# A change to a kernel

A Trainium2 kernel in raw Bass for eight cores. Each change is traced through the code before it is run; then its result is given, and at the end why.

## The inputs

From the reference program:

~~~python
D_MODEL = 1024
BATCH = 1
SEQ = 512
DEPTH = 1
N_MEM = 256
EPS = 1e-6
D_RNN = D_MODEL
LRU_BLOCKS = 8
LRU_BLOCK = D_RNN // LRU_BLOCKS
LRU_C = 8.0
CONV_W = 4
FOX_HEADS = 8
FOX_HEAD_DIM = D_MODEL // FOX_HEADS
D_FOX = FOX_HEADS * FOX_HEAD_DIM
Q_BLOCK = 128
MEM_HEADS = 4
MEM_HEAD_DIM = D_MODEL // MEM_HEADS
D_MEMATT = MEM_HEADS * MEM_HEAD_DIM
N_BRANCH = 3
D_FF = 4 * D_MODEL
OFF_LRU = 0
OFF_Q = OFF_LRU + D_RNN
OFF_K = OFF_Q + D_FOX
OFF_V = OFF_K + D_FOX
OFF_MQ = OFF_V + D_FOX
OFF_GATE = OFF_MQ + D_MEMATT
OFF_F = OFF_GATE + N_BRANCH * D_MODEL
N_IN = OFF_F + FOX_HEADS
kernel_name = 'hybrid_rglru_fox_memory_block'
_drawn_inputs = setup_inputs
def setup_inputs(seed: int = 0) -> dict:
    key = jax.random.key(seed)
    ks = jax.random.split(key, 26)
    f32 = jnp.float32
    def nrm(k, shape, fan_in):
        return jax.random.normal(k, shape, f32) * (fan_in ** -0.5)
    def gain(k):
        return 1.0 + 0.02 * jax.random.normal(k, (DEPTH, D_MODEL), f32)
    def small(k, shape):
        return 0.01 * jax.random.normal(k, shape, f32)
    a_c = jax.random.uniform(ks[8], (DEPTH, D_RNN), f32, minval=0.9, maxval=0.999)
    a0 = a_c ** (1.0 / LRU_C)
    lru_lambda = jnp.log(a0) - jnp.log1p(-a0)
    return {
        'x': jax.random.normal(ks[0], (BATCH, SEQ, D_MODEL), f32),
        'mem': jax.random.normal(ks[1], (BATCH, N_MEM, D_MODEL), f32),
        'g_mix_pre': gain(ks[2]),
        'w_in': nrm(ks[3], (DEPTH, D_MODEL, N_IN), D_MODEL),
        'conv_w': nrm(ks[4], (DEPTH, CONV_W, D_RNN), CONV_W),
        'conv_b': small(ks[5], (DEPTH, D_RNN)),
        'w_r': nrm(ks[6], (DEPTH, LRU_BLOCKS, LRU_BLOCK, LRU_BLOCK), LRU_BLOCK),
        'b_r': small(ks[7], (DEPTH, LRU_BLOCKS, LRU_BLOCK)),
        'w_i': nrm(ks[9], (DEPTH, LRU_BLOCKS, LRU_BLOCK, LRU_BLOCK), LRU_BLOCK),
        'b_i': small(ks[10], (DEPTH, LRU_BLOCKS, LRU_BLOCK)),
        'lru_lambda': lru_lambda,
        'b_f': jax.random.uniform(ks[11], (DEPTH, FOX_HEADS), f32, minval=1.0, maxval=6.0),
        'g_mem': gain(ks[12]),
        'w_mem_kv': nrm(ks[13], (DEPTH, D_MODEL, 2 * D_MEMATT), D_MODEL),
        'b_gate': small(ks[14], (DEPTH, N_BRANCH, D_MODEL)),
        'w_pa': nrm(ks[15], (DEPTH, D_RNN, D_MODEL), D_RNN),
        'w_pb': nrm(ks[16], (DEPTH, D_FOX, D_MODEL), D_FOX),
        'w_pc': nrm(ks[17], (DEPTH, D_MEMATT, D_MODEL), D_MEMATT),
        'w_o': nrm(ks[18], (DEPTH, D_MODEL, D_MODEL), D_MODEL),
        'g_mix_post': gain(ks[19]),
        'g_mlp_pre': gain(ks[20]),
        'w_up': nrm(ks[21], (DEPTH, D_MODEL, D_FF), D_MODEL),
        'w_down': nrm(ks[22], (DEPTH, D_FF, D_MODEL), D_FF),
        'g_mlp_post': gain(ks[23]),
    }
def setup_inputs(seed=0):
    import zlib
    import numpy as np
    out = dict(_drawn_inputs(seed))
    spreads = {}
    factors = {'g_mix_pre': 3.254,
     'b_r': 64.0,
     'b_i': 64.0,
     'g_mem': 8.0,
     'b_gate': 24.585,
     'g_mix_post': 10.343,
     'g_mlp_pre': 43.203,
     'g_mlp_post': 61.891,
     'conv_b': 8.0}
    for name, (base, spread) in spreads.items():
        noise = np.random.default_rng([zlib.crc32(name.encode()), seed]).standard_normal(out[name].shape)
        drawn = base * np.exp(spread * noise) if base else spread * noise
        out[name] = __import__('jax').numpy.asarray(drawn.astype(out[name].dtype))
    for name, factor in factors.items():
        out[name] = (out[name] * factor).astype(out[name].dtype)
    return out
~~~

## The kernel

This version passes the check below. Parts that the changes do not touch are left out, as marked.

~~~python
import itertools
from contextlib import ExitStack
import numpy as np
import concourse.bass as bass
import concourse.mybir as mybir
F32 = mybir.dt.float32
F32R = mybir.dt.float32r
ALU = mybir.AluOpType
ACT = mybir.ActivationFunctionType
AX = mybir.AxisListType
NCORES = 8
P = 128
T = 512
OWN = T // NCORES
RUN = OWN // 2
EARLY = T // 2
NT = T // P
D = 1024
KD = D // P
HALF = D // 2
NM = 256
MT = NM // P
HEADS = 8
# ... lines 24 to 31 left out
MEM_SCALE = float(D // MEM_HEADS) ** -0.5
MASKED = -1e30
LOG1P_TERMS = (1 / 15, 1 / 13, 1 / 11, 1 / 9, 1 / 7, 1 / 5, 1 / 3)
# ... lines 35 to 47 stand in the diff
STREAMED = [n for n, key in enumerate(SLOTS) if key[0] != "lru"]
STREAM_ROW = {n: j for j, n in enumerate(STREAMED)}
# ... lines 50 to 56 stand in the diff
        buffer[n] = min(free_at, key=lambda b: (free_at[b], b))
# ... lines 58 to 64 stand in the diff
LOAD_ORDER = sorted((n for n in range(len(SLOTS)) if n not in LRU_SLOTS[LRU_RAWS:]), key=lambda n: (SINCE[n], SLOTS[n] != ("lru", 0), n))
RAW_BUFS = 1 + max(BUFFER.values())
USES = {n: sum(BUFFER[m] == BUFFER[n] for m in BUFFER if m < n) + 1 for n in BUFFER}
GEMMS = ("q", "mq", "gc", "ga", "gb", "pa", "pc", "pb", "wo")
BANK = {g: n % 2 for n, g in enumerate(GEMMS)}
GATES, BRANCHES = ("gc", "ga", "gb"), ("pa", "pc", "pb")
# ... lines 71 to 75 left out
S_BANK = (4, 5, 6, 7)
S_HEADS = HEADS // 2
S_AT = (EARLY, EARLY + P, 0, P)
# ... lines 79 to 95 stand in the diff
    STEPS += [("forget", 0)] if _b == 0 else [("lru_gates", _b - 1)]
    STEPS += BESIDE_LRU[_b][:1]
    STEPS += [("soft", 0), ("split", 2)] if _b == 0 else []
    STEPS += [("roots", n) for n, batch in enumerate(SCAN_BATCHES) if batch[-1] == _b - 1]
    STEPS += BESIDE_LRU[_b][1:]
    STEPS += [("states", n) for n, batch in enumerate(SCAN_BATCHES) if batch[-1] == _b - 2]
# ... lines 102 to 117 stand in the diff
    STEPS += [("relu", _c)] + four(_next)[:1] + [("hidden", _c)] + four(_next)[1:]
STEPS += four("dn2") + four("dn3") + [("norm_out", 0), ("row_sum", 2)]
TURN_BANK = (4, 2, 6, 4, 2, 2)
X_TILE = (3, 1, 0, 2)
CW, CB, BR, BI, LAM = 0, 4, 5, 6, 7
N_COLS = LAM + 1
N_PARAMS = N_COLS * KD + KD * HEADS + NT * HEADS + NT + NCORES
class Link:
    def __init__(self, eng, sem):
        self.eng, self.sem, self.n = eng, sem, 0
# ... lines 128 to 131 left out
def build_program():
    nc = bass.Bass("TRN2", target_bir_lowering=False)
    dram = lambda name, shape: nc.dram_tensor(name, shape, F32, kind="ExternalInput").ap()
# ... lines 135 to 140 left out
    params_in = dram("params", [P, N_PARAMS])
    g_mix_in = dram("g_mix_cols", [P, D // RUN])
    spread_in = dram("spread_cols", [P, D // RUN + 6 * (HALF // RUN)])
    valid_row_in = dram("valid_row", [HEADS, T])
    y_out = nc.dram_tensor("y", [P, HALF], F32, kind="ExternalOutput").ap()
    ctx = ExitStack()
    with ctx:
# ... lines 148 to 150 left out
        def at(name, kib, shape, dt=F32):
            return nc.alloc_sbuf_tensor_at(name, [P] + shape, dt, offset=base + int(kib * KB))
        def sem(name):
# ... lines 154 to 160 stand in the diff
        lru_lo = [at(f"lru_lo{b}", kib, [D], F32R) for b, kib in enumerate(LRU_AT)]
        lru_hi = [at(f"lru_hi{b}", LRU_HI + 4 * b, [D], F32R) for b in range(2)]
        uT = at("uT", UT, [2, KD, T], F32R)
        u = at("u", U, [NT, D])
        own = at("own", OWNST, [KD, OWN])
# ... lines 166 to 169 left out
        nat = [at(f"nat{n}", NAT + 2 * n, [HALF]) for n in range(2)]
        mem_in = at("mem_in", F + 24, [MT, D])
        memT = at("memT", LRU_W, [2, KD, NM], F32R)
        mem_hl = at("mem_hl", LRU_W, [2, MT, D], F32R)
# ... lines 174 to 187 left out
        tri = at("tri", PR, [T])
        tri_r = at("tri_r", PR, [T], F32R)
        head_of = at("head_of", XCT + 2, [T])
        head_of_r = at("head_of_r", XCT + 2, [T], F32R)
        valid_row = at("valid_row", RR, [T])
# ... lines 193 to 198 left out
        gate = at("gate", GATE, [3, HALF])
        ya = at("ya", YA, [KD, OWN])
        yb = at("yb", YB, [KD, OWN])
# ... lines 202 to 208 stand in the diff
        x_own = at("x_own_sb", XC, [HALF])
# ... lines 210 to 221 stand in the diff
        causal = at("causal", CONST + 1.25, [OWN])
        params = at("params", CONST + 5.25, [N_PARAMS])
        ends = list(itertools.accumulate((0, N_COLS * KD, KD * HEADS, NT * HEADS, NT, NCORES)))
# ... lines 225 to 230 left out
        decay = at("decay", CONST + 4.1875, [NT, HEADS])
        decay_hl = at("decay_hl", CONST + 1.5, [2, NT, HEADS], F32R)
        slope = at("slope", CONST + 4.3125, [2, KD])
        stat = at("stat", CONST + 4.375, [4, 16])
        eps = stat[:, 0, 15:16]
        rows = at("rows", CONST + 4.625, [4, 8])
        ps = ctx.enter_context(nc.psum_tensor("ps", [P, 8, HALF], F32))
        landed = [sem(f"landed{b}") for b in range(RAW_BUFS)]
        lru_landed = [sem(f"lru_landed{b}") for b in range(LRU_RAWS)]
        lru_w_hi, lru_w_lo, lru_w_lo_first, slot_used = sem("lru_w_hi"), sem("lru_w_lo"), sem("lru_w_lo_first"), sem("slot_used")
        act_link, dve_link, pool_link = sem("act_link"), sem("dve_link"), sem("pool_link")
        rows_landed = [sem(f"rows_landed{n}") for n in range(NT + MT)]
        g_mix_landed, g_mix_ready, g_mem_ready, params_landed, spread_landed, bias_ready, late_ready = (
# ... lines 244 to 246 left out
        turned, turned_hi, turned_lo, own_ready = (
            sem("turned"), sem("turned_hi"), sem("turned_lo"), sem("own_ready"))
        nat_ready, nat_turned, nat_used = sem("nat_ready"), sem("nat_turned"), sem("nat_used")
# ... lines 250 to 256 left out
        mm_done, mm_ready = sem("mm_done"), sem("mm_ready")
# ... lines 258 to 260 left out
        scan_t, scan_a, scan_xa, scan_root, scan_in, scanned, ya_ready = (
            sem("scan_t"), sem("scan_a"), sem("scan_xa"), sem("scan_root"), sem("scan_in"), sem("scanned"), sem("ya_ready"))
        gate_in, gate_ready, merged_ready = sem("gate_in"), sem("gate_ready"), sem("merged_ready")
        fox_consts, tri_ready, valid_landed, c_done, c_ready = (
            sem("fox_consts"), sem("tri_ready"), sem("valid_landed"), sem("c_done"), sem("c_ready"))
        fox_q_done, fox_q_hi, fox_q_lo = sem("fox_q_done"), sem("fox_q_hi"), sem("fox_q_lo")
        fs_done, fs_max, fs_exp, fs_p = sem("fs_done"), sem("fs_max"), sem("fs_exp"), sem("fs_p")
        u_hl_hi, u_hl_lo, u_hl_lo_pool = sem("u_hl_hi"), sem("u_hl_lo"), sem("u_hl_lo_pool")
# ... lines 269 to 275 stand in the diff
        relued, hid_turned, hid_ready = sem("relued"), sem("hid_turned"), sem("hid_ready")
        y_ready, stored = sem("y_ready"), sem("stored")
        block = ctx.enter_context(nc.Block())
        def slot_landed(n):
            return landed[BUFFER[n]], 16 * USES[n]
# ... lines 281 to 283 left out
        def used(name, i):
            return slot_used, NUMBER[name, i] + 1
        halves = [slice(h * HALF // 2, (h + 1) * HALF // 2) for h in range(2)]
# ... lines 287 to 290 left out
        def turned_half(bank):
            return ps[:, bank, 0:2 * P].rearrange("p (j s n) -> p j s n", j=2, n=OWN)
        def chunks(t):
            return t.rearrange("p (s j) n -> p j s n", s=2)
# ... lines 295 to 308 left out
        def natural(t):
            return u[:, t].rearrange("p (k n) -> p k n", n=P)
        def split_rows(w, t):
            return uT[:, w, :, t * P:(t + 1) * P]
        @block.sync
        def _(sp):
            def load(n):
                name, i = SLOTS[n]
                if isinstance(SINCE[n], int):
                    sp.wait_ge(slot_used, SINCE[n] + 1)
                if name == "lru":
                    b = LRU_BUFFER[n]
                    sp.dma_start(lru_raw[b][:], lru_w[i]).then_inc(lru_landed[b], 16)
                    return
                b = BUFFER[n]
# ... lines 324 to 334 stand in the diff
                sp.dma_start(raw[b][:], stream[STREAM_ROW[n]]).then_inc(landed[b], 16)
            def window(n):
                sp.dma_start(u[:, X_TILE[n]], x_win[X_TILE[n]]).then_inc(rows_landed[n], 16)
# ... lines 338 to 341 left out
            sp.dma_start(wri_raw[:], wri_in.rearrange("p (h g n) -> p h g n", h=KD, g=2)).then_inc(wri_landed, 16)
            for n in LOAD_ORDER[5:10]:
                load(n)
            for t in range(MT):
# ... lines 346 to 354 stand in the diff
            link = Link(pool, pool_link)
            G.memset(ones[0:OWN + 1], 1.0).then_inc(consts_ready, 1)
            G.memset(eps, EPS).then_inc(eps_ready, 1)
# ... lines 358 to 362 left out
            for h in range(2):
                half = pair[:, h * OWN:(h + 1) * OWN]
# ... lines 365 to 370 left out
            for name, i in STEPS:
# ... lines 372 to 380 left out
                elif name == "mem_scores":
# ... lines 382 to 395 left out
                    for rows_at in (slice(0, 32), slice(32, OWN)):
# ... lines 397 to 399 left out
                        ins = G.affine_select(out=head, in_=head, compare_op=ALU.is_ge, fill=0.0,
                                              base=RUN - 1, pattern=[[0, 2], [-1, EARLY]], channel_multiplier=RUN)
                        if rows_at.start == 0:
# ... lines 403 to 413 stand in the diff
        def _(act):
            A = nc.scalar.activation
            link = Link(act, act_link)
            def split(b):
                act.wait_ge(*lru_slot_landed(b))
                if b >= 2:
                    act.wait_ge(*used("lru", b - 2))
                A(lru_hi[b % 2][:], lru_raw[b % LRU_RAWS][:], ACT.Copy).then_inc(lru_w_hi, 1)
            def norm(n):
# ... lines 423 to 433 left out
            def high(n):
# ... lines 435 to 439 left out
                elif n == NT:
                    act.wait_ge(*used("lru", KD - 1))
                dst = uT[:, 0, :, X_TILE[n] * P:(X_TILE[n] + 1) * P] if n < NT else memT[:, 0, :, (n - NT) * P:(n - NT + 1) * P]
                A(dst, src, ACT.Copy).then_inc(turned_hi, 1)
            def row_norm(n, src, ready, value):
                act.wait_ge(ready, value)
                A(ps[:, SQUARE_BANK], src, ACT.Square, accum_out=stat[:, 0, 8 + n:9 + n]).then_inc(r_sum, 1)
                act.wait_ge(r_total, n + 1)
# ... lines 448 to 455 stand in the diff
                    norm(i)
                elif name == "split":
                    split(i)
                elif name == "high_low":
                    high(i)
                elif name == "nat" and i != "yc":
                    n = NATS.index(i)
                    act.wait_ge(*used(i, 3))
                    A(nat[n % 2][:], ps[:, BANK[i]], ACT.Copy, scale=(FOX_SCALE, MEM_SCALE)[n]).then_inc(nat_ready, 1)
                elif name == "nat_turn":
                    n = NATS.index(i)
                    act.wait_ge(nat_turned, n + 1)
                    A(chunks((qT, mqT, yc)[n][:]), turned_view(NAT_BANK[n]), ACT.Copy).then_inc(nat_used, 1)
                elif name == "gate":
# ... lines 470 to 485 stand in the diff
                elif name == "forget":
                    act.wait_ge(f_done, 1)
                    A(f_row[0:2 * HEADS], ps[0:2 * HEADS, 6], ACT.Copy).then_inc(f_copied, 1)
                elif name == "soft":
# ... lines 490 to 492 left out
                    A(soft[:, 2], soft[:, 1], ACT.Exp, scale=-1.0).then_inc(soft_exp, 1)
# ... lines 494 to 547 left out
                elif name == "wk":
                    if i == 0:
                        act.wait_ge(*used("wmv", 3))
                    for h in (2 * i, 2 * i + 1):
                        act.wait_ge(*((slot_used, number + 1) if h % 2 else (fox_q_done, i + 1)))
                        A(by_head(fox_q[:, 0], h), head_rows(WK_BANK[h % 3]), ACT.Copy).then_inc(fox_q_hi, 1)
                elif name == "scores":
# ... lines 555 to 562 stand in the diff
                    A(turned_probs(0, i), turned_scores(i), ACT.Copy).then_inc(ft_hi, 1)
                elif name == "mix" and i % 2 == 0:
                    act.wait_ge(mix_done, i + 1)
                    A(mixed_rows(fox_mixed[:, i], "h s"), mixed_rows(ps[:, 4 + i % 4], "s h"), ACT.Copy).then_inc(mix_a, 1)
                elif name == "yb":
                    act.wait_ge(yb_turned, i + 1)
                    A(chunks(yb[:])[:, i], ps[:, S_BANK[i], HALF // 2:HALF // 2 + P].rearrange("p (s n) -> p s n", n=OWN),
                      ACT.Copy).then_inc(yb_ready, 1)
# ... lines 571 to 578 left out
        def _(dve):
            V = nc.vector
            link = Link(dve, dve_link)
            def low(hi_sem, value, dst, src, hi, lo_sem):
                dve.wait_ge(hi_sem, value)
                V.tensor_tensor(dst, src, hi.bitcast(F32), ALU.subtract).then_inc(lo_sem, 1)
            def norm(n):
                x = u[:, X_TILE[n]] if n < NT else mem_in[:, n - NT]
                gain, there, value = (g_mix_all, g_mix_ready, 1) if n < NT else (g_mem_all, g_mem_ready, 1)
# ... lines 588 to 594 left out
            def high_low(n):
                src = turned_bank(n)
                dst, t = (uT, X_TILE[n]) if n < NT else (memT, n - NT)
# ... lines 598 to 609 left out
            def spread(dst, columns):
                blocks = columns.shape[-1]
                return V.transpose(dst.rearrange("p (b n) -> p b n", n=RUN), columns.unsqueeze(2).broadcast_to([P, blocks, RUN]))
            def row_rstd(n):
                dve.wait_ge(r_std, n + 1)
                link(V.reciprocal(stat[:, 3, 8 + n:9 + n], stat[:, 2, 8 + n:9 + n]))
                return stat[:, 3, 8 + n:9 + n]
            def gate_sum(g):
                dve.wait_ge(*used(g, 3))
                dve.wait_ge(bias_ready, 3)
                b = GATES.index(g)
                V.tensor_tensor(gate[:, b], gate[:, b], ps[:, BANK[g]], ALU.add).then_inc(gate_in, 1)
            def branch_sum(g):
                b, out = GATES.index("g" + g[1]), ps[:, BANK[g]]
# ... lines 624 to 662 stand in the diff
                    ins = V.scalar_tensor_tensor(out=xc[b % 2][:, s:T], in0=ps[:, 4 + b % 2, 0:T - s],
                                                 scalar=cols[:, CW + CONV_W - 1 - s, b:b + 1], in1=xc[b % 2][:, s:T],
                                                 op0=ALU.mult, op1=ALU.add)
# ... lines 666 to 669 left out
            def scan(b):
# ... lines 671 to 674 left out
                V.tensor_tensor_scan(lru_t[s][:], lru_a[s][:], lru_x[s][:], 0.0, ALU.mult, ALU.add).then_inc(scanned, 1)
            for name, i in STEPS:
                number = NUMBER.get((name, i))
                if name == "norm":
                    norm(i)
# ... lines 680 to 685 stand in the diff
                    for n in range(3):
                        spread(gate[:, n], b_gate_cols[:, n]).then_inc(bias_ready, 1)
                elif name == "split" and i:
                    n = i % LRU_RAWS
                    low(lru_w_hi, i + 1, lru_lo[n][:], lru_raw[n][:], lru_hi[i % 2][:], lru_w_lo)
                elif name == "own":
                    dve.wait_ge(turned, i + 1)
# ... lines 693 to 765 left out
                elif name == "states":
                    for b in SCAN_BATCHES[i]:
                        scan(b)
                    for b in SCAN_BATCHES[i]:
                        dve.wait_ge(scanned, b + 1)
                        V.tensor_copy(ya[:, b].rearrange("p (s n) -> p s n", s=2), runs_of(lru_t[b % LRU_RING])).then_inc(ya_ready, 1)
                elif name == "mem_norms":
                    for t in range(MT):
                        norm(NT + t)
# ... lines 775 to 781 stand in the diff
                    dve.wait_ge(valid_landed, 16)
                    h = slice(0, HEADS)
                    V.tensor_scalar(valid_row[h], valid_row[h], -MASKED, MASKED, ALU.mult, ALU.add)
# ... lines 785 to 796 left out
                elif name == "scores":
                    dve.wait_ge(fs_done, i + 1)
                    keys = slice(0, S_KEYS[i])
                    link(V.reduce_max(rows[:, 0, 4 + i:5 + i], ps[:, S_BANK[i], keys], axis=AX.X))
                    V.tensor_scalar(rows[:, 1, 4 + i:5 + i], rows[:, 0, 4 + i:5 + i], -1.0, None, ALU.mult).then_inc(fs_max, 1)
# ... lines 802 to 809 stand in the diff
                    dve.wait_ge(mix_done, i + 1)
                    V.tensor_copy(mixed_rows(fox_mixed[:, i], "h s"), mixed_rows(ps[:, 4 + i % 4], "s h")).then_inc(mix_v, 1)
        @block.tensor
        def _(pe):
            mm = nc.tensor.matmul
# ... lines 815 to 833 left out
            def turn(n):
# ... lines 835 to 846 left out
                ins.then_inc(turned, 1)
            def fill(place):
                for _ in range(FILL[place]):
                    mm(ps[:, FILL_BANK, 0:P], ident[:], ident[:], start=True, stop=True)
            def rest():
                mm(ps[0:1, REST_BANK, 0:REST], ones[0:1, 0:1], ones[0:1, 0:REST], start=True, stop=True)
            def turn_blocks(src, bank, blocks):
                for n, j in enumerate(blocks):
# ... lines 855 to 864 stand in the diff
                number = NUMBER.get((name, i))
                if name == "wmv":
                    pe.wait_ge(*slot_landed(number))
                    pe.wait_ge(mm_ready, i + 1)
# ... lines 869 to 871 left out
                    for kk in range(2):
                        k = 2 * i + kk
                        for h in range(2):
                            for s in range(2):
                                c = kk * D + (2 * s + h) * NM
# ... lines 877 to 890 stand in the diff
                elif name == "nat_turn":
                    n = NATS.index(i)
                    pe.wait_ge(nat_ready, n + 1)
                    if n == 0:
                        pe.wait_ge(turned_lo, 3)
# ... lines 896 to 905 stand in the diff
                        pe.wait_ge(u2T_ready, i + 1)
                    elif c >= 2 and i == 0:
                        pe.wait_ge(relued, c - 1)
                    elif c == 0 and i == 2:
                        pe.wait_ge(mg_ready, 2)
                    half_gemm(number, u2T[:, 2 * i:2 * i + 2], UP_BANK[c], i == 0, i == 3)
                    rest()
                elif name in DOWNS:
                    c = DOWNS.index(name)
                    if i == 0:
                        pe.wait_ge(hid_ready, c + 1)
                    half_gemm(number, hidden[:, c, 2 * i:2 * i + 2], DN_BANK, c == 0 and i == 0, c == 3 and i == 3)
                    if (name, i) != ("dn3", 3):
                        rest()
                elif name == "hidden":
                    pe.wait_ge(relued, i + 1)
# ... lines 922 to 1008 left out
                elif name == "lru_gates":
# ... lines 1010 to 1015 left out
                    for g in range(2):
                        ins = mm(ps[:, 6 + g], wri_raw[:, i, g], xc[i % 2][:], start=True, stop=True)
                    ins.then_inc(ri_done, 1)
# ... lines 1019 to 1028 stand in the diff
                    pe.wait_ge(*slot_landed(number))
                    if i == 0:
# ... lines 1031 to 1038 stand in the diff
                            c = (h % 2) * D + k * P
                            ins = by_halves(WK_BANK[h % 3], k, raw[BUFFER[number]][:, c:c + P], qT[:, h], True, True)
                        ins.then_inc(slot_used if h % 2 else fox_q_done, 1)
                elif name == "scores":
                    if i == 0:
                        pe.wait_ge(c_ready, 1)
# ... lines 1045 to 1048 left out
                    dst, keys, c = ps[:, S_BANK[i], 0:S_KEYS[i]], slice(0, S_KEYS[i]), slice(S_AT[i], S_AT[i] + P)
# ... lines 1050 to 1057 left out
                elif name == "mix":
                    if i >= 4:
                        pe.wait_ge(mix_v if i % 2 else mix_a, (i - 4) // 2 + 1)
                    late, early, both = slice(EARLY, T), slice(0, EARLY), slice(0, T)
# ... lines 1062 to 1073 stand in the diff
                elif name == "row_sum":
                    pe.wait_ge(r_sum, i + 1)
# ... lines 1076 to 1083 stand in the diff
                    for h in range(2):
                        pe.wait_ge(u2_ready, h + 1)
                        turn_blocks(u2, U2_BANK[h], (2 * h, 2 * h + 1)).then_inc(u2_turned, 1)
# ... lines 1087 to 1092 left out
def kernel(**inputs):
# ... lines 1094 to 1124 left out
    for core in range(NCORES):
# ... lines 1126 to 1131 left out
        before = np.zeros(NCORES, np.float32)
        before[NCORES - core:] = 1
        in_maps.append({**same, "x_win": window.reshape(NT, P, D), "x_own": np.concatenate(np.split(mine, 2, axis=1)),
                        "params": np.concatenate(table + [valid.reshape(NT, P).T, np.tile(before, (P, 1))], axis=1),
                        "valid_row": np.tile(valid, (HEADS, 1))})
# ... lines 1137 to 1140 left out
~~~

## The check

Each version is built for the chip and then run in the instruction-level simulator with its race detector on. The run must end, and the outputs must be finite and agree with the reference within bounds. A version can fail by a data race, a semaphore race, a deadlock, NaN or inf, wrong values, a read of memory that it has not written, or a refusal by the build. The simulator fills memory that was never written with NaN and refuses most reads of bytes that still belong to an earlier tile.

## Change 1, to the kernel above

~~~diff
--- before.py
+++ after.py
@@ -35,13 +35,14 @@
 def four(name):
     return [(name, i) for i in range(4)]
 UPS, DOWNS = ("up0", "up1", "up2", "up3"), ("dn0", "dn1", "dn2", "dn3")
-BESIDE = four("q")[1:] + four("mq") + four("gc") + four("ga")
+BESIDE = four("q")[2:] + four("mq") + four("gc") + four("ga")
 BESIDE_LRU = [BESIDE[max(2 * b - 1, 0):2 * b + 1] for b in range(KD)]
-SLOTS = four("q")[:1]
+SLOTS = four("q")[:2]
 for _b in range(KD):
     SLOTS += [("lru", _b)] + BESIDE_LRU[_b]
 SLOTS += [("gb", 0), ("wmk", 0), ("gb", 1), ("wmk", 1), ("gb", 2), ("wmk", 2), ("gb", 3), ("wmk", 3)] + four("pa")
-SLOTS += four("wmv") + four("wk")[:2] + four("pc")[:1] + four("wk")[2:] + four("pc")[1:] + four("wv") + four("pb") + four("wo")
+SLOTS += four("wmv") + four("wk")[:2] + four("pc")[:1] + four("wk")[2:] + four("pc")[1:] + four("wv")
+SLOTS += [(g, i) for g in ("pb", "wo") for i in (0, 2, 1, 3)]
 SLOTS += four("up0") + four("up1") + four("up2") + four("dn0") + four("up3") + four("dn1") + four("dn2") + four("dn3")
 NUMBER = {key: n for n, key in enumerate(SLOTS)}
 LRU_SLOTS = [n for n, key in enumerate(SLOTS) if key[0] == "lru"]
@@ -50,7 +51,8 @@
 FREE_AT_FIRST = -1.0
 LATE_BUFFERS = {8: NUMBER["wmv", 1] + 0.5, 9: NUMBER["wmv", 1] + 0.5, 10: NUMBER["pc", 2] + 0.5, 11: NUMBER["pc", 2] + 0.5,
                 12: NUMBER["pc", 2] + 0.5, 13: NUMBER["pc", 3] + 0.5, 14: NUMBER["pc", 3] + 0.5, 15: NUMBER["pc", 3] + 0.5,
-                16: NUMBER["wv", 3] + 0.5, 17: NUMBER["wv", 3] + 0.5}
+                16: NUMBER["wv", 3] + 0.5, 17: NUMBER["wv", 3] + 0.5,
+                18: NUMBER["pc", 3] + 0.25, 19: NUMBER["pc", 3] + 0.25, 20: NUMBER["pc", 3] + 0.5}
 def assign(numbers, free_at):
     buffer, since = {}, {}
     for n in numbers:
@@ -58,7 +60,7 @@
         since[n] = free_at[buffer[n]]
         free_at[buffer[n]] = n
     return buffer, since
-BUFFER, SINCE = assign(STREAMED, {b: LATE_BUFFERS.get(b, FREE_AT_FIRST) for b in range(18)})
+BUFFER, SINCE = assign(STREAMED, {b: LATE_BUFFERS.get(b, FREE_AT_FIRST) for b in range(21)})
 LRU_RAWS = 3
 LRU_BUFFER, LRU_SINCE = assign(LRU_SLOTS, {b: FREE_AT_FIRST for b in range(LRU_RAWS)})
 SINCE.update(LRU_SINCE)
@@ -79,17 +81,20 @@
 S_KEYS = (T, T, EARLY, EARLY)
 S_AFTER_WK = (4, 8, 8, 8)
 MG_BANK = (2, 3)
+PB_BANK = (1, 4)
+DECAY_BANK = 6
 U2_BANK = (4, 5)
 UP_BANK = (2, 3, 2, 3)
 HID_BANK = (4, 5, 4, 5)
 DN_BANK = 1
 SUM_BANK, SQUARE_BANK = 6, 7
 FILL_BANK, REST_BANK, REST = 1, 0, 32
-FILL = {"start": 16, 1: 4, 2: 4, 3: 8, "post": 2, "first_sum": 9, "second_sum": 4, "turned": 4}
+FILL = {"start": 16, 1: 4, 2: 4, 3: 8, "post": 2, "first_sum": 9, "turned": 4}
 SCAN_BATCHES = ((0, 1), (2, 3), (4, 5), (6, 7))
 LRU_RING = 4
-STEPS = [("gain", 0), ("norm", 0), ("norm", 1), ("turn", 0), ("own", 0), ("norm", 2), ("turn", 1), ("own", 1), ("high_low", 0), ("norm", 3)]
-STEPS += [("turn", 2), ("high_low", 1), ("turn", 3), ("split", 0), ("q", 0), ("high_low", 2), ("high_low", 3), ("params", 0), ("split", 1), ("spread", 0)]
+STEPS = [("gain", 0), ("norm", 0), ("norm", 1), ("turn", 0), ("own", 0), ("params_load", 0), ("norm", 2), ("turn", 1), ("own", 1)]
+STEPS += [("high_low", 0), ("norm", 3), ("turn", 2), ("high_low", 1), ("q", 0), ("turn", 3), ("split", 0), ("q", 1), ("high_low", 2)]
+STEPS += [("high_low", 3), ("params", 0), ("split", 1), ("spread", 0)]
 for _b in range(KD):
     STEPS += [("lru", _b)] + {2: [("nat_turn", "q")], 4: [("nat_turn", "mq")]}.get(_b, [])
     STEPS += [("split", _b + 2)] if 0 < _b < KD - 2 else []
@@ -102,16 +107,16 @@
     STEPS += {1: [("nat", "q")], 2: [("mem_norms", 0)], 3: [("nat", "mq")], 5: [("gate", "gc")],
               7: [("gate", "ga")]}.get(_b, [])
 STEPS += [("turn", 4), ("high_low", 4), ("lru_gates", KD - 1), ("gb", 0), ("wmk", 0), ("mem_q", 0), ("turn", 5), ("roots", 3), ("gb", 1)]
-STEPS += [("wmk", 1), ("mem_q", 1), ("high_low", 5), ("gb", 2), ("wmk", 2), ("states", 3), ("gb", 3), ("wmk", 3), ("mem_q", 2), ("mem_q", 3)]
-STEPS += [("pa", 0), ("mem_scores", 0)] + four("pa")[1:3] + [("mem_hl", 0), ("mem_hl", 1), ("tri", 0), ("mem_turn", 0), ("pa", 3)]
-STEPS += [("branch", "pa"), ("gate", "gb"), ("mask", 0), ("mem_mix", 0), ("mem_mix", 1), ("wmv", 0), ("mem_mix", 2), ("wmv", 1), ("mem_mix", 3), ("wmv", 2)]
-STEPS += [("decay", 0), ("wmv", 3), ("nat", "yc"), ("wk", 0), ("nat_turn", "yc"), ("wk", 1), ("pc", 0), ("wk", 2), ("scores", 0)]
-STEPS += [("wk", 3), ("pc", 1), ("scores", 1), ("u_hl", 3), ("u_hl", 2), ("scores", 2), ("scores", 3), ("u_hl", 0)]
+STEPS += [("wmk", 1), ("mem_q", 1), ("high_low", 5), ("gb", 2), ("wmk", 2), ("states", 3), ("gb", 3), ("wmk", 3), ("mem_q", 2), ("mem_q", 3), ("gate", "gb"), ("tri", 0)]
+STEPS += [("pa", 0), ("mem_scores", 0)] + four("pa")[1:3] + [("mem_hl", 0), ("mem_hl", 1), ("mem_turn", 0), ("pa", 3)]
+STEPS += [("branch", "pa"), ("mask", 0), ("decay", 0), ("late", 0), ("mem_mix", 0), ("mem_mix", 1), ("wmv", 0), ("mem_mix", 2), ("wmv", 1), ("mem_mix", 3), ("wmv", 2)]
+STEPS += [("wmv", 3), ("nat", "yc"), ("wk", 0), ("nat_turn", "yc"), ("wk", 1), ("pc", 0), ("wk", 2), ("scores", 0)]
+STEPS += [("wk", 3), ("pc", 1), ("scores", 1), ("u_hl", 2), ("u_hl", 3), ("scores", 2), ("scores", 3), ("u_hl", 0)]
 STEPS += [("prob_turn", 0), ("prob_turn", 1), ("u_hl", 1), ("pc", 2), ("prob_turn", 2), ("prob_turn", 3), ("pc", 3)]
 STEPS += [("mix", 0), ("mix", 1), ("branch", "pc")] + [("mix", k) for k in range(2, KD)]
-STEPS += four("wv")[:2] + [("yb", 0)] + four("wv")[2:3] + [("yb", 1)] + four("wv")[3:] + [("yb", 2)] + four("pb")[:1] + [("yb", 3)]
-STEPS += four("pb")[1:] + [("branch", "pb")] + four("wo")
-STEPS += [("post", 0), ("row_sum", 0), ("row_sum", 1), ("turn_u2", 0)] + four("up0")
+STEPS += four("wv")[:2] + [("yb", 0), ("wv", 2), ("yb", 1), ("wv", 3), ("yb", 2), ("pb_early", 0), ("pb_early", 2), ("yb", 3)]
+STEPS += [("pb_early", 1), ("pb_early", 3), ("pb", 0), ("pb", 2), ("merge", 0), ("pb", 1), ("pb", 3), ("wo", 0), ("merge", 1), ("wo", 2)]
+STEPS += [("wo", 1), ("wo", 3), ("post", 0), ("row_sum", 0), ("turn_u2", 0)] + four("up0")[:2] + [("norm_h1", 0), ("row_sum", 1)] + four("up0")[2:]
 for _c, _next in enumerate(("up1", "up2", "dn0", "dn1")):
     if _c == 3:
         STEPS += four("up3")
@@ -154,7 +159,7 @@
             return ctx.enter_context(nc.semaphore(name))
         RAW, LRU_W, LRU_HI, UT, U, F, PR, XC, XCT, RR, GATE, OWNST, YA, YC, YB, QT, MQT, NAT, MERGED, CONST = (
             0, 64, 72, 80, 112, 128, 160, 168, 170, 174, 176, 182, 184, 186, 188, 190, 192, 194, 198, 200)
-        SLOT_AT = [RAW + 8 * b for b in range(8)] + [LRU_W, LRU_HI, U, U + 8, PR, F, F + 8, UT + 24, F + 16, F + 24]
+        SLOT_AT = [RAW + 8 * b for b in range(8)] + [LRU_W, LRU_HI, U, U + 8, PR, F, F + 8, UT + 24, F + 16, F + 24, UT, UT + 16, UT + 8]
         raw = [at(f"raw{b}", kib, [2 * D]) for b, kib in enumerate(SLOT_AT)]
         LRU_AT = (LRU_W, LRU_W + 4, YC)
         lru_raw = [at(f"lru_raw{b}", kib, [D]) for b, kib in enumerate(LRU_AT)]
@@ -202,7 +207,7 @@
         yc = at("yc", YC, [KD, OWN])
         prod = nat[1]
         merged = at("merged", MERGED, [HALF])
-        spread_cols = at("spread_cols", MERGED, [D // RUN + 6 * (HALF // RUN)])
+        spread_cols = at("spread_cols", CONST + 1.75, [D // RUN + 6 * (HALF // RUN)])
         g_mem_cols = spread_cols[:, 0:D // RUN]
         b_gate_cols, late_cols = (spread_cols[:, a:a + 3 * HALF // RUN].rearrange("p (g n) -> p g n", g=3)
                                   for a in (D // RUN, D // RUN + 3 * HALF // RUN))
@@ -210,12 +215,14 @@
         g_post = at("g_post", OWNST, [HALF])
         g_pre2 = at("g_pre2", MQT, [HALF])
         g_post2 = at("g_post2", YA, [HALF])
-        h1 = at("h1", UT, [HALF])
-        u2 = at("u2", UT + 2, [HALF])
-        branch = at("branch", UT + 4, [HALF])
-        u2T = at("u2T", UT + 6, [KD, OWN])
-        mg = at("mg", UT + 8, [KD, OWN])
-        hidden = at("hidden", UT + 12, [4, KD, OWN])
+        h1 = at("h1", QT, [HALF])
+        u2 = at("u2", RR, [HALF])
+        branch = at("branch", MERGED, [HALF])
+        u2T = at("u2T", XCT + 2, [KD, OWN])
+        mg = at("mg", XCT, [KD, OWN])
+        hidden = at("hidden", GATE, [4, KD, OWN])
+        g_both = at("g_both", GATE + 4, [HALF])
+        x_pre2 = at("x_pre2", YB, [HALF])
         relu = nat
         ident = at("ident", CONST, [P])
         pair = at("pair", CONST + 0.75, [P])
@@ -269,7 +276,7 @@
         ft_done, ft_hi, ft_lo = sem("ft_done"), sem("ft_hi"), sem("ft_lo")
         mix_done, mix_a, mix_v, yb_nat, yb_turned, yb_ready = (
             sem("mix_done"), sem("mix_a"), sem("mix_v"), sem("yb_nat"), sem("yb_turned"), sem("yb_ready"))
-        mg_turned, mg_ready, late_landed = sem("mg_turned"), sem("mg_ready"), sem("late_landed")
+        pb_done, mg_turned, mg_ready, late_landed = sem("pb_done"), sem("mg_turned"), sem("mg_ready"), sem("late_landed")
         r_sum, r_total, r_std, h1_ready, u2_ready, u2_turned, u2T_ready = (
             sem("r_sum"), sem("r_total"), sem("r_std"), sem("h1_ready"), sem("u2_ready"), sem("u2_turned"),
             sem("u2T_ready"))
@@ -324,11 +331,13 @@
                 if b in (8, 9) and USES[n] == 1:
                     sp.wait_ge(mm_done, 4)
                 elif b in (10, 11) and USES[n] == 1:
-                    sp.wait_ge(u_hl_lo, NT - 1)
-                    sp.wait_ge(u_hl_lo_pool, 1)
+                    sp.wait_ge(u_hl_lo, 2)
+                    sp.wait_ge(u_hl_lo_pool, 2)
                 elif b == 12 and USES[n] == 1:
                     sp.wait_ge(ft_done, 4)
-                elif b in (13, 14, 15) and USES[n] == 1:
+                elif b in (18, 19) and USES[n] == 1:
+                    sp.wait_ge(mix_done, KD // 2)
+                elif b in (13, 14, 15, 20) and USES[n] == 1:
                     sp.wait_ge(mix_done, KD)
                 elif b in (16, 17) and USES[n] == 1:
                     sp.wait_ge(*used("wv", 3))
@@ -346,9 +355,10 @@
                 sp.dma_start(mem_in[:, t], mem_rows[t]).then_inc(rows_landed[NT + t], 16)
             for n in LOAD_ORDER[10:]:
                 load(n)
-            sp.wait_ge(y_ready, 1)
-            sp.dma_start(y_out, branch[:]).then_inc(stored, 16)
-            sp.wait_ge(stored, 16)
+            for h, c in enumerate(halves):
+                sp.wait_ge(y_ready, h + 1)
+                sp.dma_start(y_out[:, c], branch[:, c]).then_inc(stored, 16)
+            sp.wait_ge(stored, 32)
         @block.gpsimd
         def _(pool):
             G = nc.gpsimd
@@ -403,11 +413,11 @@
                             link(ins)
                         else:
                             ins.then_inc(fox_consts, 1)
-                elif name == "u_hl" and i == NT - 1:
+                elif name == "u_hl" and i >= 2:
                     pool.wait_ge(fs_done, 2)
                     link(G.tensor_copy(split_rows(0, i), natural(i)))
                     G.tensor_tensor(split_rows(1, i), natural(i), split_rows(0, i).bitcast(F32), ALU.subtract).then_inc(u_hl_lo_pool, 1)
-                elif (name, i) == ("gate", "gb"):
+                elif (name, i) == ("branch", "pa"):
                     pool.wait_ge(*used("pa", 3))
                     pool.dma_start(x_own[:], x_own_in).then_inc(late_landed, 16)
         @block.scalar
@@ -448,8 +458,6 @@
                 A(stat[:, 2, 8 + n:9 + n], ps[:, SUM_BANK, n:n + 1], ACT.Sqrt, scale=1.0 / D, bias=eps).then_inc(r_std, 1)
             act.dma_start(g_mix_cols[:], g_mix_in).then_inc(g_mix_landed, 16)
             nc.scalar.preload_act_table(ACT.Sqrt)
-            act.dma_start(params[:], params_in).then_inc(params_landed, 16)
-            act.dma_start(spread_cols[:], spread_in).then_inc(spread_landed, 16)
             for name, i in STEPS:
                 number = NUMBER.get((name, i))
                 if name == "norm":
@@ -470,16 +478,19 @@
                     b = GATES.index(i)
                     act.wait_ge(gate_in, b + 1)
                     A(gate[:, b], gate[:, b], ACT.Tanh, scale=0.5).then_inc(gate_ready, 1)
-                elif name == "branch" and i == "pb":
-                    for h in range(2):
-                        act.wait_ge(mg_turned, h + 1)
-                        A(chunks(mg[:])[:, 2 * h:2 * h + 2], turned_half(MG_BANK[h]), ACT.Copy, scale=0.5).then_inc(mg_ready, 1)
+                elif name == "merge":
+                    act.wait_ge(mg_turned, i + 1)
+                    A(chunks(mg[:])[:, 2 * i:2 * i + 2], turned_half(MG_BANK[i]), ACT.Copy, scale=0.5).then_inc(mg_ready, 1)
                 elif name == "post":
                     nc.scalar.preload_act_table(ACT.Sqrt)
                     row_norm(0, ps[:, BANK["wo"]], *used("wo", 3))
+                elif name == "norm_h1":
                     row_norm(1, h1[:], h1_ready, 1)
                 elif name == "norm_out":
                     row_norm(2, ps[:, DN_BANK], slot_used, NUMBER["dn3", 3] + 1)
+                elif name == "params_load":
+                    act.dma_start(params[:], params_in).then_inc(params_landed, 16)
+                    act.dma_start(spread_cols[:], spread_in).then_inc(spread_landed, 16)
                 elif name == "params":
                     act.wait_ge(params_landed, 16)
                     A(wf[:, :, 0], wf_raw[:], ACT.Copy).then_inc(wf_hi, 1)
@@ -555,8 +566,8 @@
                     act.wait_ge(fs_max, i + 1)
                     A(fox_p[:, i, 0:S_KEYS[i]], ps[:, S_BANK[i], 0:S_KEYS[i]], ACT.Exp, bias=rows[:, 1, 4 + i:5 + i],
                       accum_out=rows[:, 2, 4 + i:5 + i]).then_inc(fs_exp, 1)
-                elif name == "u_hl" and i < NT - 1:
-                    act.wait_ge(fs_done, 2 if i == 2 else 4)
+                elif name == "u_hl" and i < 2:
+                    act.wait_ge(fs_done, 4)
                     A(split_rows(0, i), natural(i), ACT.Copy).then_inc(u_hl_hi, 1)
                 elif name == "prob_turn":
                     act.wait_ge(ft_done, i + 1)
@@ -624,39 +635,47 @@
                 dve.wait_ge(*used(g, 3))
                 dve.wait_ge(gate_ready, b + 1)
                 if g == "pa":
-                    for n, dst in enumerate((g_post, g_pre2, g_post2)):
-                        spread(dst[:], late_cols[:, n]).then_inc(late_ready, 1)
-                    dve.wait_ge(late_ready, 3)
                     V.scalar_tensor_tensor(out=merged[:], in0=gate[:, b], scalar=1.0, in1=out, op0=ALU.add,
                                            op1=ALU.mult).then_inc(merged_ready, 1)
                     return
-                dve.wait_ge(merged_ready, BRANCHES.index(g))
-                for c in [slice(0, HALF)] if g == "pc" else halves:
-                    link(V.scalar_tensor_tensor(out=prod[:, c], in0=gate[:, b, c], scalar=1.0, in1=out[:, c], op0=ALU.add,
-                                                op1=ALU.mult))
-                    V.tensor_tensor(merged[:, c], merged[:, c], prod[:, c], ALU.add).then_inc(merged_ready, 1)
+                dve.wait_ge(merged_ready, 1)
+                link(V.scalar_tensor_tensor(out=prod[:], in0=gate[:, b], scalar=1.0, in1=out, op0=ALU.add, op1=ALU.mult))
+                V.tensor_tensor(merged[:], merged[:], prod[:], ALU.add).then_inc(merged_ready, 1)
+            def merge(h):
+                c, b = halves[h], GATES.index("gb")
+                dve.wait_ge(*(used("pb", 3) if h else (pb_done, 1)))
+                dve.wait_ge(gate_ready, b + 1)
+                dve.wait_ge(merged_ready, 2)
+                link(V.scalar_tensor_tensor(out=prod[:, c], in0=gate[:, b, c], scalar=1.0, in1=ps[:, PB_BANK[h], 0:HALF // 2],
+                                            op0=ALU.add, op1=ALU.mult))
+                V.tensor_tensor(merged[:, c], merged[:, c], prod[:, c], ALU.add).then_inc(merged_ready, 1)
+                if h:
+                    dve.wait_ge(late_ready, 3)
+                    dve.wait_ge(late_landed, 16)
+                    link(V.tensor_tensor(g_both[:], g_post[:], g_pre2[:], ALU.mult))
+                    link(V.tensor_tensor(x_pre2[:], x_own[:], g_pre2[:], ALU.mult))
             def post():
-                dve.wait_ge(late_landed, 16)
                 dve.wait_ge(r_sum, 1)
-                link(V.tensor_tensor(branch[:], ps[:, BANK["wo"]], g_post[:], ALU.mult))
+                link(V.tensor_tensor(branch[:], ps[:, BANK["wo"]], g_both[:], ALU.mult))
                 rstd = row_rstd(0)
-                V.scalar_tensor_tensor(out=h1[:], in0=branch[:], scalar=rstd, in1=x_own[:], op0=ALU.mult,
+                for c in halves:
+                    V.scalar_tensor_tensor(out=u2[:, c], in0=branch[:, c], scalar=rstd, in1=x_pre2[:, c],
+                                           op0=ALU.mult, op1=ALU.add).then_inc(u2_ready, 1)
+                link(V.tensor_tensor(h1[:], ps[:, BANK["wo"]], g_post[:], ALU.mult))
+                V.scalar_tensor_tensor(out=h1[:], in0=h1[:], scalar=rstd, in1=x_own[:], op0=ALU.mult,
                                        op1=ALU.add).then_inc(h1_ready, 1)
-                rstd = row_rstd(1)
-                for c in halves:
-                    V.scalar_tensor_tensor(out=u2[:, c], in0=h1[:, c], scalar=rstd, in1=g_pre2[:, c],
-                                           op0=ALU.mult, op1=ALU.mult).then_inc(u2_ready, 1)
             def relu_out(c):
                 dve.wait_ge(slot_used, NUMBER[UPS[c], 3] + 1)
                 if c >= 2:
                     dve.wait_ge(hid_turned, c - 1)
-                V.tensor_scalar(relu[c % 2][:], ps[:, UP_BANK[c]], 0.0, None, ALU.max).then_inc(relued, 1)
+                V.tensor_scalar(relu[c % 2][:], ps[:, UP_BANK[c]], stat[:, 3, 9:10], 0.0, ALU.mult, ALU.max).then_inc(relued, 1)
             def norm_out():
                 dve.wait_ge(r_sum, 3)
                 link(V.tensor_tensor(branch[:], ps[:, DN_BANK], g_post2[:], ALU.mult))
                 rstd = row_rstd(2)
-                V.scalar_tensor_tensor(out=branch[:], in0=branch[:], scalar=rstd, in1=h1[:], op0=ALU.mult,
-                                       op1=ALU.add).then_inc(y_ready, 1)
+                for c in halves:
+                    V.scalar_tensor_tensor(out=branch[:, c], in0=branch[:, c], scalar=rstd, in1=h1[:, c], op0=ALU.mult,
+                                           op1=ALU.add).then_inc(y_ready, 1)
             def convolve(b):
                 dve.wait_ge(xc_begun, b + 1)
                 for s in range(1, CONV_W):
@@ -680,6 +699,13 @@
                 elif name == "gain":
                     dve.wait_ge(g_mix_landed, 16)
                     spread(g_mix_all[:], g_mix_cols[:]).then_inc(g_mix_ready, 1)
+                elif name == "late":
+                    for n, dst in enumerate((g_post, g_pre2, g_post2)):
+                        spread(dst[:], late_cols[:, n]).then_inc(late_ready, 1)
+                elif name == "merge":
+                    merge(i)
+                elif name == "norm_h1":
+                    row_rstd(1)
                 elif name == "spread":
                     dve.wait_ge(spread_landed, 16)
                     spread(g_mem_all[:], g_mem_cols).then_inc(g_mem_ready, 1)
@@ -775,7 +801,7 @@
                 elif name == "decay":
                     dve.wait_ge(c_done, 1)
                     h = slice(0, HEADS)
-                    link(V.tensor_tensor(valid_row[h], ps[h, 3], valid_row[h], ALU.add))
+                    link(V.tensor_tensor(valid_row[h], ps[h, DECAY_BANK], valid_row[h], ALU.add))
                     link(V.tensor_copy(c_rows[h], valid_row[h]))
                     V.tensor_tensor(c_rows[32:32 + HEADS], valid_row[h], c_rows[h].bitcast(F32), ALU.subtract).then_inc(c_ready, 1)
                 elif name == "mask":
@@ -802,8 +828,8 @@
                     dve.wait_ge(fs_exp, i + 1)
                     link(V.reciprocal(rows[:, 3, 4 + i:5 + i], rows[:, 2, 4 + i:5 + i]))
                     V.tensor_scalar(fox_p[:, i, keys], fox_p[:, i, keys], rows[:, 3, 4 + i:5 + i], None, ALU.mult).then_inc(fs_p, 1)
-                elif name == "u_hl" and i < NT - 1:
-                    low(u_hl_hi, (2, 3, 1)[i], split_rows(1, i), natural(i), split_rows(0, i), u_hl_lo)
+                elif name == "u_hl" and i < 2:
+                    low(u_hl_hi, i + 1, split_rows(1, i), natural(i), split_rows(0, i), u_hl_lo)
                 elif name == "prob_turn":
                     low(ft_hi, i + 1, turned_probs(1, i), turned_scores(i), turned_probs(0, i), ft_lo)
                 elif name == "mix" and i % 2:
@@ -855,10 +881,10 @@
                     ins = nc.tensor.transpose(ps[:, bank, n * P:(n + 1) * P], src[:, j * P:(j + 1) * P], ident[:])
                 return ins
             OF_ROWS = {"q": (own, own_ready, 2), "mq": (own, own_ready, 2), "gc": (own, own_ready, 2), "ga": (own, own_ready, 2),
-                       "gb": (own, own_ready, 2), "pc": (yc, nat_used, 3), "pa": (ya, ya_ready, KD), "pb": (yb, yb_ready, 2),
+                       "gb": (own, own_ready, 2), "pc": (yc, nat_used, 3), "pa": (ya, ya_ready, KD),
                        "wo": (mg, mg_ready, 1)}
             BANK_READ = {"gc": (nat_ready, 1), "ga": (nat_ready, 2), "gb": (gate_in, 1), "pa": (gate_in, 2), "pc": (gate_in, 3),
-                         "pb": (merged_ready, 1), "wo": (merged_ready, 2)}
+                         "wo": (merged_ready, 2)}
             pe.wait_ge(consts_ready, 3)
             fill("start")
             for name, i in STEPS:
@@ -877,14 +903,12 @@
                                 ins = mm(ps[s * OWN:(s + 1) * OWN, WMV_BANK + h, 0:NM], mem_mixed[:, k, 2 * s + h],
                                          raw[BUFFER[number]][:, c:c + NM], start=k == 0, stop=k == KD - 1)
                     ins.then_inc(slot_used, 1)
-                elif name in GEMMS:
+                elif name in GEMMS and name != "pb":
                     rows_t, ready, value = OF_ROWS[name]
                     if i == 0:
                         pe.wait_ge(ready, value)
                         if name in BANK_READ:
                             pe.wait_ge(*BANK_READ[name])
-                    elif name == "pb" and i == 1:
-                        pe.wait_ge(ready, 4)
                     elif name == "wo" and i == 1:
                         pe.wait_ge(ready, 2)
                     half_gemm(number, rows_t[:, 2 * i:2 * i + 2], BANK[name], i == 0, i == 3)
@@ -896,10 +920,26 @@
                     elif n == 1:
                         pe.wait_ge(norm_sum, NT + MT)
                     turn_blocks(nat[n % 2], NAT_BANK[n], range(4)).then_inc(nat_turned, 1)
-                elif (name, i) == ("branch", "pb"):
-                    for h in range(2):
-                        pe.wait_ge(merged_ready, 3 + h)
-                        turn_blocks(merged, MG_BANK[h], (2 * h, 2 * h + 1)).then_inc(mg_turned, 1)
+                elif name == "merge":
+                    pe.wait_ge(merged_ready, 3 + i)
+                    turn_blocks(merged, MG_BANK[i], (2 * i, 2 * i + 1)).then_inc(mg_turned, 1)
+                elif name in ("pb", "pb_early"):
+                    half = 0 if name == "pb_early" else 1
+                    number = NUMBER["pb", i]
+                    if name == "pb_early":
+                        pe.wait_ge(*slot_landed(number))
+                        pe.wait_ge(yb_ready, 2 + 2 * (i % 2))
+                        if i == 0:
+                            pe.wait_ge(merged_ready, 1)
+                    for kk in range(2):
+                        for h in range(2):
+                            c = kk * D + h * HALF + half * HALF // 2
+                            ins = mm(ps[h * OWN:(h + 1) * OWN, PB_BANK[half], 0:HALF // 2], yb[:, 2 * i + kk],
+                                     raw[BUFFER[number]][:, c:c + HALF // 2], start=i == 0 and kk == 0, stop=i == 3 and kk == 1)
+                    if half:
+                        ins.then_inc(slot_used, 1)
+                    elif i == 3:
+                        ins.then_inc(pb_done, 1)
                 elif name in UPS:
                     c = UPS.index(name)
                     if c == 0 and i < 2:
@@ -1019,10 +1059,9 @@
                 elif name == "decay":
                     pe.wait_ge(tri_ready, 1)
                     pe.wait_ge(decay_ready, 1)
-                    pe.wait_ge(mm_ready, 4)
                     for t in range(NT):
                         for w in range(2):
-                            ins = mm(ps[0:HEADS, 3, t * P:T], decay_hl[:, w, t], tri_r[:, 0:T - t * P],
+                            ins = mm(ps[0:HEADS, DECAY_BANK, t * P:T], decay_hl[:, w, t], tri_r[:, 0:T - t * P],
                                      start=t == 0 and w == 0, stop=t == NT - 1 and w == 1)
                     ins.then_inc(c_done, 1)
                 elif name == "wk":
@@ -1031,8 +1070,6 @@
                         pe.wait_ge(nat_used, 1)
                         pe.wait_ge(merged_ready, 1)
                     for h in (2 * i, 2 * i + 1):
-                        if h == 2:
-                            pe.wait_ge(c_ready, 1)
                         if h >= 3:
                             pe.wait_ge(fox_q_lo, h - 2)
                         for k in range(KD):
@@ -1062,12 +1099,12 @@
                     for j, columns in ((2, late), (3, late), (0, late), (0, early), (1, both)):
                         if i == 0 and j == 2:
                             pe.wait_ge(ft_lo, 2)
-                            pe.wait_ge(u_hl_lo, 1)
+                            pe.wait_ge(u_hl_lo_pool, 1)
                         elif i == 0 and j == 3:
-                            pe.wait_ge(u_hl_lo_pool, 1)
+                            pe.wait_ge(u_hl_lo_pool, 2)
                         elif i == 0:
                             pe.wait_ge(ft_lo, 4)
-                            pe.wait_ge(u_hl_lo, j + 2)
+                            pe.wait_ge(u_hl_lo, j + 1)
                         ins = product(ps[:, 4 + i % 4, columns], lambda w: uT[:, w, i, j * P:(j + 1) * P],
                                       lambda w: fox_pT[:, w, j, columns], j == 2, j == 1)
                     ins.then_inc(mix_done, 1)
@@ -1076,8 +1113,8 @@
                     if i:
                         pe.wait_ge(r_std, i)
                     mm(ps[:, SUM_BANK, i:i + 1], pair[:], stat[:, 0, 8 + i:9 + i], start=True, stop=True).then_inc(r_total, 1)
-                    if i < 2:
-                        fill(("first_sum", "second_sum")[i])
+                    if i == 0:
+                        fill("first_sum")
                 elif name == "post":
                     fill("post")
                 elif name == "turn_u2":
~~~

### Trace

1. Hunks in order.
 - SLOTS/BESIDE: q1 moves ahead of lru 0; pb and wo slots go 0,2,1,3.
 - Buffers 18, 19, 20 are added at UT, UT+16, UT+8.
 - PB_BANK (1,4) and DECAY_BANK 6 appear, and the "second_sum" fill goes.
 - STEPS: params_load, an earlier tri, an earlier decay, late, pb_early, merge, norm_h1.
 - spread_cols moves to CONST+1.75. h1, u2, branch, u2T, mg and hidden leave UT. g_both and x_pre2 are new.
 - pb_done is new. SP waits change for buffers 10, 11, 18, 19, 20, and the y store is split in two.
 - Pool takes u_hl 2 and 3. x_own's DMA moves to branch pa.
 - ACT gets merge and norm_h1. DVE gets merge, late, a new post, a relu scaled by rstd, and norm_out in halves.
 - PE: pb in column halves, merge transposes, decay in bank 6 without the mm_ready wait, wk without c_ready, new mix waits.

2. Does slot_used still count in slot order? BESIDE now has 14 entries. b=0 takes q2, b=1 takes q3 and mq0, b=3 takes mq3 and gc0, b=5 takes gc3 and ga0, b=7 takes ga3 only. nat q follows q3 in b=1, and gate gc follows gc3 in b=5. ga0 in b=5 waits nat_ready 2, produced at the end of b=3. PE increments once per slot. For pb only the second pass increments, in order 0,2,1,3, and pb and wo have that order in SLOTS too. The counts agree.

3. Are chunks 0,2,1,3 ready when read? `"p (s j) n -> p j s n", s=2` gives k = 4s+j. merge 0 makes mg k = 0,1,4,5. wo 0 reads 0,1 and wo 2 reads 4,5, with mg_ready 1. wo 1 waits mg_ready 2 before reading 2,3. yb 0 and 1 give k = 0,4,1,5. pb_early 0 waits 2, and pb_early 1 waits 2+2=4. Each read has its data.

4. Do the new slots overwrite live uT? uT is 2 x 8 x 512 x 4 B, with w=0 at 80..96 and w=1 at 96..112 KiB, 2 KiB per k. Slots 18 (80..88) and 19 (96..104) hold k 0..3, read by mix 0..3. `sp.wait_ge(mix_done, KD // 2)` is 4. Slot 20 (88..96) holds k 4..7 of w=0 and waits 8. All old tail tensors have left UT, so these slots have no later tenant.

5. u_hl: Pool does 2 then 3 (u_hl_lo_pool 1, 2), and DVE does 0 then 1 (u_hl_lo 1, 2). mix 0 visits j=2 (pool 1), j=3 (pool 2), j=0 (lo 1), j=1 (lo 2). DVE's low waits u_hl_hi 1, 2, matching ACT's order. SP waits 2 and 2 before loading over U. Closed by those counts.

6. pb banks. Bank 1 half 0 waits merged_ready 1. The two h outputs lie on partitions 0..63 and 64..127, so one start does not clear the other's quadrants (the Trainium skill's PSUM page makes the zero region bank x quadrants written). Bank 4 held yb 0's transpose, which ACT read. pb_early 1 waits yb_ready 4 before pb 0 writes bank 4. DVE merge 0 reads bank 1 after pb_done while PE writes bank 4, so the banks differ. Later fills in bank 1 follow the transposes that waited merged_ready 3.

7. Aliases.
 - g_both sits at 180..182, which is gate[2]. merge 1 links the reading instruction before g_both is written.
 - x_pre2 sits at YB, after used("pb", 3).
 - hidden covers 176..184, and hidden[3] lands on g_post. It is written only after relu results, which DVE issues after post.
 - g_post, g_pre2 and g_post2 are written in late, after DVE's wait on used("pa", 3) in branch pa. PE is past mem_q and gb by then.
 - branch at MERGED is written after r_sum 1, which follows wo 3 and both transposes.
 - spread_cols takes 512 B at CONST+1.75..2.25. decay_hl ends at 1.75. The names up to 4.1875 are left out.

8. Decay in bank 6, tri earlier, WK_BANK, and what mem_turn uses: the deciding lines are left out. The printed parts show scores waiting c_ready before bank 6 is reused. No fault is visible in them.

9. Scaling: u2 = wo·g_post·g_pre2·rstd0 + x·g_pre2 = h1·g_pre2. The missing rstd1 > 0 is applied in `V.tensor_scalar(relu..., stat[:, 3, 9:10], 0.0, ALU.mult, ALU.max)`. norm_h1's row_rstd links stat[3,9] first, so the algebra holds. Waits: PE row_sum 1 follows up0 0 and 1 and needs r_sum 2 from ACT, which needs h1_ready. DVE sends that without any PE result past r_std 0, so there is no cycle.

10. The new post reads the wo result a second time, late. DVE issues: branch from bank 0; u2 half 0 (u2_ready 1); u2 half 1 (u2_ready 2); then `V.tensor_tensor(h1[:], ps[:, BANK["wo"]], g_post[:], ALU.mult)`. BANK["wo"] is 8 % 2 = 0. Who writes bank 0 next? PE after row_sum 0: turn_u2 waits u2_ready 1 and 2 and transposes into banks 4 and 5. up0 0 waits u2T_ready 1 and runs half_gemm into bank 2. Then `rest()` does mm into `ps[0:1, REST_BANK, 0:REST]`, with REST_BANK = 0, columns 0..31 of partition 0, start=True. Is that ordered after the h1 read? PE's known waits cover u2_ready 2, posted before the h1 read, and u2T_ready. h1_ready is waited on only by ACT in norm_h1, whose step comes after turn_u2 and up0 0, 1. PE first learns of it through r_sum 2 in row_sum 1, after two rest() calls.

11. Could u2T_ready carry the order? Only if DVE made the u2T copies behind h1. The copies are in left-out lines. ACT copies mg in the same form. The printed DVE tail ends at mix, while ACT has an unprinted tail after yb. If ACT makes them, u2T_ready 1 depends on DVE only up to the u2 halves. The old post read bank 0 once, with a link before h1 and u2, so every rest() followed that read. The new second read loses this. In time the read of 512 columns would probably end before the four up0 matmuls do, so values may survive, but nothing orders the pair. By the PSUM page, a TensorE write and a VectorE read on one bank x quadrant collide, and these two also share bytes.

12. y halves: y_ready 1 and 2, stored 32. The DMA of half 0 touches other columns than DVE's half 1. Closed.

13. Weighing: slots, aliases, chunk order and scaling hold. The remaining fault is step 10, PE's rest() into bank 0 against DVE's late read of wo for h1, unordered unless an unseen DVE copy intervenes. A data race is the forecast, with values likely right otherwise.

Verdict before the run: it fails with a data race (chance of passing: 32 in 100).

### Result

The version failed with a data race.

~~~text
PsumBankConflict: PSUM bank conflict (core 0): PE WRITE(ps) and the earlier DVE READ(ps) both use PSUM bank 0, partitions 0-31, and nothing orders them: the earlier instruction is DVE instruction #205 and engine PE is only synchronized with DVE instructions through #204.
Prior Instruction I-1175 : DVE TensorTensor out=[dt.float32@h1_129_set:[[512, 128], [1, 512]]] in=[dt.float32@ps_set:[[4096, 128], [1, 512]], dt.float32@g_post_126_set:[[512, 128], [1, 512]]] op=AluOpType.mult  update:S[dve_link]++1
Current Instruction I-2596 :  PE Matmult out=[dt.float32@ps_set:[[4096, 1], [1, 32]]] in=[dt.float32@ones_141_set:[[128, 1], [1, 32]], dt.float32@ones_141_set:[[128, 1], [1, 1]]] start_tensor_calc=True stop_tensor_calc=True tile_size=(32, 32) tile_position=(0, 0) 
~~~

## Trying a fix

Step 10 found this fault. DVE #205 is the second wo read, writing h1; PE knows DVE only through #204, the second u2 half. The write is `rest()` in up0. PE needs `h1_ready` before it; moving `REST_BANK` would need another bank free during all the ups and downs.

~~~diff
--- before.py
+++ after.py
@@ -950,4 +950,6 @@
                         pe.wait_ge(mg_ready, 2)
                     half_gemm(number, u2T[:, 2 * i:2 * i + 2], UP_BANK[c], i == 0, i == 3)
+                    if c == 0 and i == 0:
+                        pe.wait_ge(h1_ready, 1)
                     rest()
                 elif name in DOWNS:
~~~

`h1_ready` is posted by the DVE instruction that follows the linked read of bank 0, so its count of 1 proves that read finished before the first `rest()`. DVE reaches it needing nothing from up0, so no cycle arises, and later rests follow in queue order. No memory is added. The risk is a second fault further on, in the reused banks or the left-out tail, that the first report stopped short of. Chance of passing: 84 in 100.

The patched version passed the check.

The run confirms that `h1_ready` 1 orders the second `wo` read before the first `rest()`, and that no further fault shows; it was not run on a chip. The patch cures the fault. It gives up the overlap of `up0` 1 with the `h1` work, and it waits for the add as well as the read. By the printed code, issuing the linked `h1` product before the `u2` halves should also order it; that was not run.

## Why change 1 failed

The deciding rule is the message's: two engines on the same PSUM bank and partitions with nothing between them to order them. The old `post` read bank 0 on DVE once, linked before `u2_ready`, and `row_sum` 1 stood before all of `up0`. The PSUM page of the Trainium skill adds that such an overlap raises `PSUM_COLLISION` and can corrupt data. A chip would be harmed whenever the two overlap; how often is not run.

The trace in hindsight. Step 10 decided it, and it holds. The message settles step 11's open doubt: `u2T_ready` carries no order past the second `u2` half. Step 11's timing remark, that the read would probably end first, is a guess and not run. Step 8 rested on left-out lines for bank 6 and the wk banks, and step 7 left the names above `decay_hl` open. The patched version keeps both arrangements and met no fault in the simulator, which settles nothing about a chip.

To carry over. When a change adds a read of a PSUM bank after the semaphore that lets another engine go on, check that every later write by another engine to that bank and those partitions, dummy matmuls such as `rest()` included, is ordered after the added read, directly or through other waits.
